# A change to a kernel

A Trainium2 kernel in raw Bass. Each change is traced through the code before it is run; then its result is given, and at the end why.

## The inputs

From the reference program:

~~~python
D_MODEL = 1024
BATCH = 1
SEQ = 1024
DEPTH = 1
DEC_BATCH = 8
DEC_SEQ = 4
PAST_LEN = 8192
PAGE_SIZE = 128
N_META = 16
CHUNK = 64
EPS = 1e-6
SSM_EXPAND = 2
D_INNER = SSM_EXPAND * D_MODEL
SSM_HEAD_DIM = 64
SSM_HEADS = D_INNER // SSM_HEAD_DIM
SSM_GROUPS = 4
SSM_STATE = 128
SSM_CONV = 4
SSM_XBC = D_INNER + 2 * SSM_GROUPS * SSM_STATE
GDN_HEADS = 8
GDN_DK = 128
GDN_DV = 128
GDN_CONV = 4
GDN_QKV = GDN_HEADS * (2 * GDN_DK + GDN_DV)
D_FF = 2816
FFN_CONV = 3
IN_SIZES = (D_INNER, SSM_XBC, SSM_HEADS, GDN_QKV, GDN_HEADS, GDN_HEADS, GDN_HEADS * GDN_DV, D_MODEL, D_MODEL)
IN_DIM = sum(IN_SIZES)
kernel_name = "hybrid_ssd_gdn_convffn_meta_step"
~~~

The reference program's inputs, by name, type and shape:

~~~text
x_prompt: float32 [1, 1024, 1024]
x_sample: float32 [8, 4, 1024]
state_ssm: float32 [1, 8, 32, 64, 128]
state_ssm_conv: float32 [1, 8, 3, 3072]
state_gdn: float32 [1, 8, 8, 128, 128]
state_gdn_conv: float32 [1, 8, 3, 3072]
state_ffn_conv: float32 [1, 8, 2, 2816]
meta_tokens: float32 [16, 1024]
norm_mix_w: float32 [1, 1024]
w_in: float32 [1, 1024, 11312]
ssm_conv_w: float32 [1, 4, 3072]
ssm_conv_b: float32 [1, 3072]
ssm_dt_bias: float32 [1, 32]
ssm_a_log: float32 [1, 32]
ssm_d: float32 [1, 32]
ssm_norm_w: float32 [1, 2048]
gdn_conv_w: float32 [1, 4, 3072]
gdn_dt_bias: float32 [1, 8]
gdn_a_log: float32 [1, 8]
gdn_norm_w: float32 [1, 128]
w_ssm_out: float32 [1, 2048, 1024]
w_gdn_out: float32 [1, 1024, 1024]
w_o: float32 [1, 1024, 1024]
norm_ffn_w: float32 [1, 1024]
w_up: float32 [1, 1024, 5632]
ffn_conv_w: float32 [1, 3, 2816]
ffn_conv_b: float32 [1, 2816]
w_down: float32 [1, 2816, 1024]
norm_f_w: float32 [1024]
~~~

## The kernel

This version passes the check below. Parts that the changes do not touch are left out, as marked.

~~~python
from contextlib import ExitStack, contextmanager
import numpy as np
import concourse.bass as bass
from concourse import mybir
ALU = mybir.AluOpType
ACT = mybir.ActivationFunctionType
AX = mybir.AxisListType.X
F32 = mybir.dt.float32
F32R = mybir.dt.float32r
BF16 = mybir.dt.bfloat16
P = 128
DM = 1024
KD = DM // P
# ... lines 14 to 33 left out
TQ, TL = TP - DEAD, T - DEAD
NTAIL = ((0, 352), (352, 352), (704, TL - 704))
# ... lines 36 to 46 left out
class Event:
    def __init__(self, nc, name, per=1):
        self.sem, self.per = nc.alloc_semaphore(name), per
    def at(self, rnd, k=None):
        return self.per * rnd + (self.per if k is None else k) + 1
    def ahead(self, rnd):
        return self.per * rnd + 1
class Loads:
    def __init__(self, nc, name, places, dmas=1, primed=0):
        self.sems = [nc.alloc_semaphore(f"{name}{i}") for i in range(places)]
        self.dmas, self.primed = dmas, primed
    def prime(self, eng):
        for s in self.sems:
            eng.sem_inc(s, self.primed)
    def at(self, rnd):
        return 16 * self.dmas * (rnd + 1) + self.primed
    def ahead(self, rnd):
        return 16 * self.dmas * rnd + self.primed
def prime(eng, *events):
    for e in events:
        eng.sem_inc(e.sem, 1)
# ... lines 68 to 71 left out
def allocator(ctx, nc):
    def sb(name, shape, dt=F32):
        return ctx.enter_context(nc.sbuf_tensor(name, shape, dt))
# ... lines 75 to 79 left out
def mix_phase(nc, d, xh, xl, scratch, sums, place, selT, tab, con, ones, w, temp, wh, wl, O, late_out):
# ... lines 81 to 83 left out
    HK, WB = KD // 2, GW[0]
# ... lines 85 to 90 left out
    with phase(nc) as ctx:
# ... lines 92 to 123 left out
        views, at = {}, 0
# ... lines 125 to 130 left out
        raw, size, soft, small, logs, adt, acc, diff, eb0, eb1, by_channel, seq_wide = views.values()
        gw, at = cut(flat, old_at, KD, 48), old_at + KD * 48
        bias, alog, rate = cut(flat, at, 48), cut(flat, at + 48, H), cut(flat, at + 48 + H, H)
        assert at + 48 + 2 * H <= old_at + XT * 3 * NB
        at = old_at + XT * 3 * NB
# ... lines 136 to 148 left out
        w_in = Loads(nc, "p_w_in", 4)
# ... lines 150 to 156 left out
        stored = Loads(nc, "p_stored", 2)
        eps_set, squared, folded, sq_used, ln_done, rstd_done, scaled = (Event(nc, f"p_{n}", k) for n, k in (
# ... lines 159 to 198 left out
        def form_ready(eng, f, b):
            if f in (0, 1, 6, X12):
                eng.wait_ge(scaled.sem, scaled.at(2 * b + (f in (6, X12)), 1 if f in (0, X12) else 2))
# ... lines 202 to 223 left out
        def _(sp):
# ... lines 225 to 228 left out
            def load(p, quarter):
                u, half = divmod(quarter, 2)
                sp.dma_start(w[:, u, HK * half:HK * (half + 1), :], d["w_in"][2 * p + u, :, HK * half:HK * (half + 1), :]).then_inc(
                    w_in.sems[quarter], 16)
# ... lines 233 to 255 left out
            def store(u, p):
                sp.wait_ge(finished[u].sem, finished[u].at(p))
                sp.dma_start(scratch[2 * tile_pair(p) + u], O[:, u, :]).then_inc(late_out if p == LASTP else stored.sems[u], 16)
# ... lines 259 to 266 left out
            for p in range(PAIRS):
# ... lines 268 to 303 left out
                if p == SELECT + 4:
                    for u in range(2):
                        sp.wait_ge(stored.sems[u], stored.at(SILU - 1))
# ... lines 307 to 319 left out
            for u in range(2):
                sp.wait_ge(stored.sems[u], stored.at(LASTP - 1))
        @block.tensor
        def _(pe):
            prime(pe, sq_used, first_product, *product, ev["product"], ev["raw_mm"], ev["sums_mm"], ev["seq_mm"], ev["turned"])
            def sums_of_squares(g):
# ... lines 326 to 328 left out
                for half in range(2):
                    if g < 2:
                        pe.wait_ge(folded.sem, folded.at(g, half + 1))
                    else:
                        pe.wait_ge(squared.sem, squared.at(g, half + 1))
                    ks = HK // 2 if g < 2 else HK
# ... lines 335 to 338 left out
            def first_unit(g, u, half):
# ... lines 340 to 343 left out
                if g == 3 and u == 0 and half == 0:
                    pe.wait_ge(rstd_done.sem, rstd_done.at(3))
# ... lines 346 to 458 left out
        def _(act):
# ... lines 460 to 463 left out
            def square(g):
                act.wait_ge(x_in.sems[g], x_in.at(0))
                for half in range(2):
                    if g:
                        act.wait_ge(sq_used.sem, sq_used.at(g - 1, half + 1))
                    act.activation(squares[half][:, :, 0:GW[g // 2]], x[:, HK * half:HK * (half + 1), columns(g // 2, g % 2)],
                                   ACT.Square).then_inc(squared.sem, 1)
            def root(g):
# ... lines 472 to 477 left out
                act.activation(roots[g][:, 0:n], roots[g][:, 0:n], ACT.Exp, scale=-0.5).then_inc(rstd_done.sem, 1)
# ... lines 479 to 486 left out
            def first_split(q):
                act.wait_ge(w_in.sems[q], w_in.at(0))
                act.activation(first_wh[q], w[:, q // 2, HK * (q % 2):HK * (q % 2 + 1), :], ACT.Copy).then_inc(first_hi.sem, 1)
            def first_finish(g):
# ... lines 491 to 494 left out
                if g == 2:
                    act.wait_ge(scaled.sem, scaled.at(3, 2))
                for u in range(2):
                    act.activation(first_out[b][u][:, h, :], first_bank(g, u), ACT.Silu).then_inc(first_silu.sem, 1)
            def split(s):
# ... lines 500 to 503 left out
                else:
                    p, j = unit_of(s)
                    if j in (A11, A12, A22):
                        quarter = {A11: 0, A12: 1, A22: 3}[j]
                        act.wait_ge(w_in.sems[quarter], w_in.at(p + 1))
# ... lines 509 to 534 left out
            def free_out(u, p):
                if p:
                    act.wait_ge(stored.sems[u], stored.ahead(p))
# ... lines 538 to 551 left out
            def negated(out, c0, n, k):
                act.wait_ge(ev["turned"].sem, ev["turned"].at(0, k))
                act.activation(tab["naccT"][0:3 * H, c0:c0 + n], gps[0:3 * H, out, 0:n], ACT.Copy, scale=-1.0).then_inc(
                    ev["nacct_done"].sem, 1)
            def gates(p, j):
# ... lines 557 to 574 left out
                if (p, j) == (GATE + 3, 5):
                    act.preload_act_table_set("natural_log_exp_and_others")
                    act.wait_ge(ev["acc_done"].sem, ev["acc_done"].at(0, 2))
                    act.activation(tab["E"][0:C, :, :], acc[0:C, :, :], ACT.Exp).then_inc(ev["decays_done"].sem, 1)
# ... lines 579 to 669 left out
        def _(dve):
# ... lines 671 to 675 left out
            def fold(g):
                n = GW[g // 2]
                for half in range(2):
                    dve.wait_ge(squared.sem, squared.at(g, half + 1))
                    dve.tensor_tensor(squares[half][:, 0:HK // 2, 0:n], squares[half][:, 0:HK // 2, 0:n],
                                      squares[half][:, HK // 2:HK, 0:n], ALU.add).then_inc(folded.sem, 1)
            def scale(g):
                cols, n = columns(g // 2, g % 2), GW[g // 2]
                dve.wait_ge(rstd_done.sem, rstd_done.at(g))
                for k in range(KD):
                    ins = dve.scalar_tensor_tensor(out=x[:, k, cols], in0=x[:, k, cols], scalar=nw[:, k:k + 1],
                                                   in1=roots[g][:, 0:n], op0=ALU.mult, op1=ALU.mult)
                    if k % HK == HK - 1:
                        ins.then_inc(scaled.sem, 1)
# ... lines 690 to 708 left out
            def join(p, k, b):
                u, half, which, n = {1: (0, 0, 0, 1), 2: (1, 1, 0, 2), 3: (1, 0, 0, 1), 4: (0, 1, 1, 2)}[k]
                if k == 1:
                    if p > CONV:
                        dve.wait_ge(stored.sems[0], stored.ahead(p))
# ... lines 714 to 716 left out
                if k == 2:
                    if p > CONV:
                        dve.wait_ge(stored.sems[1], stored.ahead(p))
# ... lines 720 to 750 left out
            def turned(out, c0, n, k):
                dve.wait_ge(ev["nacct_done"].sem, ev["nacct_done"].at(0, k))
                dve.tensor_copy(accT[0:3 * H, c0:c0 + n], gps[0:3 * H, out, 0:n]).then_inc(ev["acct_done"].sem, 1)
            def gates(p, j):
# ... lines 755 to 778 left out
                if (p, j) == (GATE + 3, 3):
                    dve.wait_ge(masks_cast.sem, masks_cast.at(0))
                    dve.wait_ge(ev["sums_mm"].sem, ev["sums_mm"].at(0, 1))
                    dve.tensor_copy(acc[0:C, 0:NC, :].rearrange("p t h -> p (t h)"), gps[0:C, 0, 0:NC * H]).then_inc(ev["acc_done"].sem, 1)
                    dve.tensor_copy(acc[0:TS, NC, :], gps[0:TS, 0, NC * H:NCH * H]).then_inc(ev["acc_done"].sem, 1)
# ... lines 784 to 786 left out
                    dve.tensor_copy(parts[0:C, :, 0, :], acc[0:C, :, :]).then_inc(ev["parts_done"].sem, 1)
                    dve.wait_ge(ev["parts_done"].sem, ev["parts_done"].at(0, 1))
                    dve.tensor_tensor(rest0[0:C, :, :], acc[0:C, :, :], parts[0:C, :, 0, :], ALU.subtract).then_inc(ev["rest_done"].sem, 1)
# ... lines 790 to 795 left out
                if (p, j) == (GATE + 4, 3):
                    dve.wait_ge(ev["decays2_done"].sem, ev["decays2_done"].at(0, 1))
                    dve.tensor_tensor(diff[0:C, 0:NC, :].rearrange("p t h -> p (t h)"), gps[0:C, 1, 0:NC * H],
                                      acc[0:C, 0:NC, :].rearrange("p t h -> p (t h)"), ALU.subtract).then_inc(ev["diff_done"].sem, 1)
# ... lines 800 to 823 left out
            def first_form(b):
                dve.wait_ge(scaled.sem, scaled.at(2 * b + 1, 1))
# ... lines 826 to 828 left out
            def third_form(b):
                second = columns(b, 1)
                dve.wait_ge(scaled.sem, scaled.at(2 * b + 1, 2))
# ... lines 832 to 904 left out
        def _(pool):
            prime(pool, S_made, *old_put, *new_got, made)
            pool.memset(ones[:, :], 1.0).then_inc(made.sem, 1)
            def sums_of(p):
                a11, a21, a22 = w[:, 0, 0:HK, :], w[:, 1, 0:HK, :], w[:, 1, HK:KD, :]
                for quarter in (0, 2, 3):
                    pool.wait_ge(w_in.sems[quarter], w_in.at(p + 1))
# ... lines 912 to 917 left out
            def last_sum(p):
                pool.wait_ge(w_in.sems[1], w_in.at(p + 1))
# ... lines 920 to 968 left out
def scan_phase(nc, d, tab, con, scratch, mixed, sums, chunk0, late_out, scan_out):
# ... lines 970 to 976 left out
    with phase(nc) as ctx:
# ... lines 978 to 988 left out
        D, X, TL = buf("D", [P, 2, 2, HG // 2, CW]), buf("X", [P, HG // 2, CW]), buf("TL", [P, HG // 2, CW])
# ... lines 990 to 1032 left out
        stored = Loads(nc, f"{tag}_stored", len(cd))
# ... lines 1034 to 1071 left out
        def at(tile, t, n=c):
            return tab[tile][0:n, bass.ds(t, 1), :].rearrange("p a m -> p (a m)")
# ... lines 1074 to 1076 left out
        def _(sp):
# ... lines 1078 to 1088 left out
            def store(t, u):
                sp.wait_ge(v_yg.sem, v_yg.at(t))
                sp.wait_ge(v_ys.sem, v_ys.at(t))
                sp.dma_start(mixed[:, :, bass.ds(t * C, C)].rearrange("m p n -> p m n"),
                                       cd[u][:, XT + GT:, :]).then_inc(scan_out if t == NC - 1 else stored.sems[u], 16)
            sp.sem_inc(loaded.sems[0], 16)
            sp.sem_inc(sums_in.sems[0], 16)
            sp.sem_inc(gates_in.sems[0], 16)
# ... lines 1097 to 1099 left out
            for i in range(NC // 2 - 1):
                for u in range(2):
# ... lines 1102 to 1104 left out
                    sp.wait_ge(stored.sems[u], stored.at(i))
                    load_gates(2 * i + u + 2, u)
            store(NC - 2, 0)
            sp.wait_ge(stored.sems[0], stored.at(NC // 2 - 1))
# ... lines 1109 to 1121 left out
            sp.wait_ge(stored.sems[1], stored.at(NC // 2 - 2))
            sp.wait_ge(stored.sems[0], stored.at(NC // 2 - 1))
            sp.wait_ge(state_out.sems[0], state_out.at(0))
        @block.tensor
        def _(pe):
# ... lines 1127 to 1145 left out
            def body(t, u, r, first, last):
# ... lines 1147 to 1357 left out
        def _(act):
# ... lines 1359 to 1390 left out
            def body(t, u, r, first, last):
# ... lines 1392 to 1494 left out
        def _(dve):
# ... lines 1496 to 1529 left out
            def body(t, u, r, first, last):
# ... lines 1531 to 1657 left out
                for hb in range(2):
                    dve.wait_ge(m_KS.sem, m_KS.at(r, hb + 1))
                    dve.wait_ge(v_vb.sem, v_vb.at(r))
                    dve.wait_ge(v_ss.sem, v_ss.at(r if last else r + 1))
# ... lines 1662 to 1700 left out
        def _(pool):
# ... lines 1702 to 1705 left out
            def body(t, u, r, first, last):
# ... lines 1707 to 1734 left out
def run_phase(nc, d, tab, con, mixed, place, states_out, scan_out):
# ... lines 1736 to 1749 left out
    with phase(nc) as ctx:
# ... lines 1751 to 1759 left out
        D, X, TL = buf("D", [P, 2, 2, HB, c]), buf("X", [P, HB, c]), buf("TL", [P, HB, c])
# ... lines 1761 to 1828 left out
        def _(sp):
# ... lines 1830 to 1841 left out
            for j in range(2 * G):
                if j == 2 * G - 2:
# ... lines 1844 to 1846 left out
                    sp.dma_start(place[:, 2, :, 0:NTAIL[0][1]], mixed[0:KD, :, DEAD:DEAD + NTAIL[0][1]].rearrange("k p n -> p k n")).then_inc(next_in, 16)
# ... lines 1848 to 2446 left out
def deep_phase(nc, tag, source, ku, nu, w_in, groups, gates, hi, lo, raw, states_out):
    CN = CQ
    ng, total, pairs = max(groups) + 1, 3 * KD * nu, KD // 2
    with phase(nc) as ctx:
# ... lines 2451 to 2456 left out
        raw_in, sg_in = Loads(nc, f"{tag}_raw_in", nu), Loads(nc, f"{tag}_sg_in", 2)
# ... lines 2458 to 2461 left out
        read, summed, hi_done, lo_done = pair("read", ng), pair("summed"), pair("hi_done"), pair("lo_done")
        block = ctx.enter_context(nc.Block())
        def steps(eng, start, body):
            for n in range(3):
                start(n)
                with eng.Fori(0, pairs - 1) as i:
                    for u in range(2):
                        body(n, 2 * i + u, u, pairs * n + i, (KD * n + 2 * i + u) * nu)
                for u in range(2):
                    body(n, KD - 2 + u, u, pairs * (n + 1) - 1, (KD * (n + 1) - 2 + u) * nu)
# ... lines 2472 to 2477 left out
        def after_next(n, m, u, rnd, s0, unit):
            on, unit_ = divmod(unit + 2, nu)
            tile, rnd_, u_ = (KD * n + m + 1, rnd + u, 1 - u) if on else (KD * n + m, rnd, u)
            return s0 + unit + 2, place(u_, unit_), raw_place(u_, unit_), (tile if ahead == nu else rnd_) + 1
        @block.sync
        def _(sp):
            for s in range(ahead):
                ring.load(sp, s, s, s)
            def body(n, m, u, rnd, s0):
                c0, cn = NTAIL[n]
                sp.wait_ge(summed[u].sem, summed[u].ahead(rnd))
                for a in range(2):
                    sp.dma_start(sg[:, u, a:a + 1, 0:cn], gates[bass.ds(m + KD * a, 1), :, DEAD + c0:DEAD + c0 + cn]
                                          .rearrange("g p n -> p g n")).then_inc(sg_in.sems[u], 16)
                for unit in range(nu):
                    s = s0 + unit
                    if isinstance(s, int) and s + ahead >= total:
                        continue
                    at = (s + ahead) % (KD * nu) if isinstance(s, int) else s + ahead - n * KD * nu
                    ring.load(sp, s + ahead, at, raw_place(u, unit))
            steps(sp, lambda n: None, body)
        @block.gpsimd
        def _(pool):
            for n, (c0, cn) in enumerate(NTAIL):
                for y in range(nu):
# ... lines 2503 to 2506 left out
                    pool.dma_start(source_of(y)[:, :, 0:cn], source[y * ku:(y + 1) * ku, :, DEAD + c0:DEAD + c0 + cn].rearrange(
                        "k p n -> p k n")).then_inc(raw_in.sems[y], 16)
        @block.tensor
        def _(pe):
            prime(pe, ring.used)
            def body(n, m, u, rnd, s0):
                cn = NTAIL[n][1]
                pe.wait_ge(read[u].sem, read[u].ahead(rnd))
                for unit in range(nu):
                    g = groups[unit]
                    pe.wait_ge(ring.lo_done.sem, ring.lo_done.at(s0 + unit))
                    for half, ks in enumerate(halves):
                        pe.wait_ge(y_lo.sem, y_lo.at(nu * n + unit, half + 1))
                        ins = ring.product(pe, place(u, unit), ps[:, ng * u + g, 0:cn],
                                           lambda k: yh[:, unit * ku + k, 0:cn], lambda k: yl[:, unit * ku + k, 0:cn],
                                           unit == 0 or groups[unit - 1] != g, unit == nu - 1 or groups[unit + 1] != g, ks)
                    ins.then_inc(ring.used.sem, 1)
            steps(pe, lambda n: None, body)
# ... lines 2525 to 2527 left out
        def _(act):
            prime(act, y_hi, *hi_done, ring.hi_done)
            def convert(n, unit):
                cn, k = NTAIL[n][1], unit * ku
                if n or unit:
                    act.wait_ge(raw_in.sems[unit], raw_in.at(n if unit else n - 1))
                if n:
                    act.wait_ge(ring.used.sem, ring.used.at((KD * n - 1) * nu + unit))
                for ks in halves:
                    act.activation(yh[:, k + ks[0]:k + ks[-1] + 1, 0:cn], source_of(unit)[:, ks[0]:ks[-1] + 1, 0:cn], ACT.Copy).then_inc(y_hi.sem, 1)
# ... lines 2538 to 2543 left out
            def body(n, m, u, rnd, s0):
                c0, cn = NTAIL[n]
                for unit in range(nu):
                    s, parts, at, loads = after_next(n, m, u, rnd, s0, unit)
                    if not (isinstance(s, int) and s >= total):
                        ring.split_hi(act, s, parts, at, loads)
                    if isinstance(m, int) and m == KD - 1 and n < 2:
                        convert(n + 1, unit)
                act.wait_ge(summed[u].sem, summed[u].at(rnd))
                if n == 0:
                    act.wait_ge(states_out, STATES_OUT)
                act.activation(hi[:, bass.ds(m, 1), c0:c0 + cn], v[:, u, :, 0:cn], ACT.Copy).then_inc(hi_done[u].sem, 1)
            steps(act, start, body)
        @block.vector
        def _(dve):
            prime(dve, y_lo, *read, *summed, *lo_done, ring.lo_done)
            def convert(n, unit):
                cn, k = NTAIL[n][1], unit * ku
                for half, ks in enumerate(halves):
                    dve.wait_ge(y_hi.sem, y_hi.at(nu * n + unit, half + 1))
                    part = slice(k + ks[0], k + ks[-1] + 1)
                    dve.tensor_tensor(yl[:, part, 0:cn], source_of(unit)[:, ks[0]:ks[-1] + 1, 0:cn],
# ... lines 2566 to 2572 left out
            def body(n, m, u, rnd, s0):
                c0, cn = NTAIL[n]
                for unit in range(nu):
                    s, parts, at, _ = after_next(n, m, u, rnd, s0, unit)
                    if not (isinstance(s, int) and s >= total):
                        ring.split_lo(dve, s, parts, at)
                    if isinstance(m, int) and m == KD - 1 and n < 2 and unit < nu - 1:
                        convert(n + 1, unit)
                dve.wait_ge(ring.used.sem, ring.used.at(end_of(s0)))
                dve.wait_ge(sg_in.sems[u], 32 * rnd + 32)
                for a in range(2):
                    dve.tensor_tensor(sg[:, u, a, 0:cn], ps[:, 2 * u + a, 0:cn], sg[:, u, a, 0:cn], ALU.mult).then_inc(read[u].sem, 1)
                dve.wait_ge(read[u].sem, read[u].at(rnd))
                dve.wait_ge(lo_done[u].sem, lo_done[u].ahead(rnd))
                dve.tensor_tensor(v[:, u, 0, 0:cn], sg[:, u, 0, 0:cn], sg[:, u, 1, 0:cn], ALU.add).then_inc(summed[u].sem, 1)
                if isinstance(m, int) and m == KD - 1 and n < 2:
                    convert(n + 1, nu - 1)
                dve.wait_ge(hi_done[u].sem, hi_done[u].at(rnd))
                if n == 0:
                    dve.wait_ge(states_out, STATES_OUT)
                dve.tensor_tensor(lo[:, bass.ds(m, 1), c0:c0 + cn], v[:, u, :, 0:cn],
                                                hi[:, bass.ds(m, 1), c0:c0 + cn].bitcast(F32), ALU.subtract).then_inc(lo_done[u].sem, 1)
            steps(dve, start, body)
HEAD = 5
def down_phase(nc, d, source, x, x2, ones, raw, head):
    CN, ku, nu = CQ, FT // 2, 2
    total, pairs, last = 3 * KD * nu, KD // 2, len(NTAIL) - 1
    with phase(nc) as ctx:
        sb = allocator(ctx, nc)
        yh, yl = sb("down_yh", [P, ku * nu, CN], F32R), sb("down_yl", [P, ku * nu, CN], F32R)
        ring = Splitter(nc, sb, "down", d["w_down"], ku, 2 * nu)
        sq, acc, rstd = (sb(f"down_{n}", [P, 2, CN]) for n in ("sq", "acc", "rstd"))
        w, eps = sb("down_nw", [P, KD]), sb("down_eps", [P, 1])
# ... lines 2606 to 2612 stand in the diff
        parts = (range(HEAD // 2 + 1), range(HEAD // 2 + 1, HEAD), range(HEAD, ku))
        head_hi, head_lo = Event(nc, "down_head_hi"), Event(nc, "down_head_lo")
# ... lines 2615 to 2620 stand in the diff
            for n in range(3):
                start(n)
                if n == 0:
                    for u in range(2):
                        body(0, u, u, 0, u * nu)
                with eng.Fori(1 if n == 0 else 0, pairs - 1) as i:
                    for u in range(2):
                        body(n, 2 * i + u, u, pairs * n + i, (KD * n + 2 * i + u) * nu)
                if n:
                    norm(n - 1)
                for u in range(2):
                    body(n, KD - 2 + u, u, pairs * (n + 1) - 1, (KD * (n + 1) - 2 + u) * nu)
            norm(last)
        @block.sync
        def _(sp):
            def load_x(n):
                c0, cn = NTAIL[n]
                sp.dma_start(x[:, :, c0:c0 + cn], x2[:, :, c0:c0 + cn]).then_inc(x_in.sems[n], 16)
            def start(n):
                if n:
                    load_x(n)
                if n == 1:
                    sp.dma_start(w[:, :], d["norm_f"]).then_inc(w_in.sems[0], 16)
            sp.dma_start(ring.raw[:, 0, HEAD:ku, :], d["w_down"][0, :, HEAD:ku, :]).then_inc(ring.loaded.sems[0], 16)
            for s in range(1, 2 * nu):
                if s == 2:
                    sp.wait_ge(ring.loaded.sems[0], ring.loaded.at(0))
                ring.load(sp, s, s, s)
            load_x(0)
            def body(n, m, u, rnd, s0):
                for unit in range(nu):
                    s = s0 + unit
                    if isinstance(s, int) and s + 2 * nu >= total:
                        continue
                    at = (s + 2 * nu) % (KD * nu) if isinstance(s, int) else s + 2 * nu - n * KD * nu
# ... lines 2656 to 2661 stand in the diff
                    sp.dma_start(d["y"][:, ks, c0:c0 + cn], x[:, ks, c0:c0 + cn]).then_inc(stored.sems[0], 16)
            steps(sp, start, body, norm)
# ... lines 2664 to 2670 stand in the diff
                    if n:
                        pool.wait_ge(y_lo.sem, y_lo.at(nu * (n - 1) + y))
                    pool.dma_start(raw[:, y, :, 0:cn], source[y * ku:(y + 1) * ku, :, c0:c0 + cn].rearrange(
                        "k p n -> p k n")).then_inc(raw_in.sems[y], 16)
            def start(n):
                if n >= 2:
                    pool.wait_ge(summed.sem, summed.at(n - 2))
                pool.memset(acc[:, n % 2, :], 0.0).then_inc(cleared.sem, 1)
                if n < last:
                    load(n + 1)
# ... lines 2681 to 2691 stand in the diff
            pe.wait_ge(head_lo.sem, head_lo.at(0))
            def body(n, m, u, rnd, s0):
                cn = NTAIL[n][1]
                pe.wait_ge(read[u].sem, read[u].ahead(rnd))
                for unit in range(nu):
                    ahead = isinstance(s0, int) and s0 + unit == 0
                    if not ahead:
                        pe.wait_ge(ring.lo_done.sem, ring.lo_done.at(s0 + unit))
                    for part, ks in enumerate(parts):
                        pe.wait_ge(y_lo.sem, y_lo.at(nu * n + unit, part + 1))
                        if ahead and ks[0] == HEAD:
                            pe.wait_ge(ring.lo_done.sem, ring.lo_done.at(0))
                        ins = ring.product(pe, unit, ps[:, u, 0:cn], lambda k: yh[:, unit * ku + k, 0:cn],
                                           lambda k: yl[:, unit * ku + k, 0:cn], unit == 0, unit == nu - 1, ks)
# ... lines 2706 to 2715 stand in the diff
            prime(act, y_hi, head_hi, ring.hi_done, ln_done, rstd_done, *squared)
            def convert(n, unit, then=lambda: None):
                cn, k = NTAIL[n][1], unit * ku
                if unit or n:
                    act.wait_ge(raw_in.sems[unit], raw_in.at(n if unit else n - 1))
                if n:
                    act.wait_ge(ring.used.sem, ring.used.at((KD * n - 1) * nu + unit))
                for part, ks in enumerate(parts):
                    act.activation(yh[:, k + ks[0]:k + ks[-1] + 1, 0:cn], raw[:, unit, ks[0]:ks[-1] + 1, 0:cn], ACT.Copy).then_inc(y_hi.sem, 1)
                    if part == 1:
                        then()
            def split_rest():
                act.wait_ge(ring.loaded.sems[0], ring.loaded.at(0))
                act.activation(ring.hi[0][:, HEAD:ku, :], ring.raw[:, 0, HEAD:ku, :], ACT.Copy).then_inc(ring.hi_done.sem, 1)
            def start(n):
                if n == 0:
# ... lines 2732 to 2736 left out
            def body(n, m, u, rnd, s0):
                c0, cn = NTAIL[n]
                for unit in range(nu):
                    s = s0 + unit + 2
                    if not (isinstance(s, int) and s >= total):
                        ring.split_hi(act, s, unit, (1 - u) * nu + unit, rnd + u + 1)
                    if isinstance(m, int) and m == KD - 1 and n < last:
                        convert(n + 1, unit)
                act.wait_ge(read[u].sem, read[u].at(rnd))
                act.wait_ge(added[u].sem, added[u].ahead(rnd))
                act.activation(sq[:, u:u + 1, 0:cn], x[:, bass.ds(m, 1), c0:c0 + cn], ACT.Square).then_inc(squared[u].sem, 1)
            def norm(n):
                cn = NTAIL[n][1]
                if n == 0:
                    act.wait_ge(eps_set.sem, eps_set.at(0))
                act.wait_ge(summed.sem, summed.at(n))
                act.wait_ge(rstd_done.sem, rstd_done.ahead(n))
                if n >= 2:
                    act.wait_ge(scaled.sem, scaled.at(n - 2))
                act.activation(rstd[:, n % 2, 0:cn], pn[:, n % 2, 0:cn], ACT.Ln, bias=eps[:, 0:1],
                               scale=1.0 / DM).then_inc(ln_done.sem, 1)
                act.wait_ge(ln_done.sem, ln_done.at(n))
                act.activation(rstd[:, n % 2, 0:cn], rstd[:, n % 2, 0:cn], ACT.Exp, scale=-0.5).then_inc(rstd_done.sem, 1)
            steps(act, start, body, norm)
        @block.vector
        def _(dve):
            prime(dve, y_lo, head_lo, ring.lo_done, eps_set, scaled, *read)
            dve.memset(eps[:, :], EPS).then_inc(eps_set.sem, 1)
            def convert(n, unit, then=lambda: None):
                cn, k = NTAIL[n][1], unit * ku
                for part, ks in enumerate(parts):
                    dve.wait_ge(y_hi.sem, y_hi.at(nu * n + unit, part + 1))
                    at = slice(k + ks[0], k + ks[-1] + 1)
                    dve.tensor_tensor(yl[:, at, 0:cn], raw[:, unit, ks[0]:ks[-1] + 1, 0:cn],
# ... lines 2771 to 2781 left out
                                      ALU.subtract).then_inc(head_lo.sem, 1)
                    convert(0, 0, split_rest)
                    convert(0, 1, lambda: ring.split_lo(dve, 1, 1, 1))
            def body(n, m, u, rnd, s0):
                c0, cn = NTAIL[n]
                for unit in range(nu):
                    s = s0 + unit + 2
                    if not (isinstance(s, int) and s >= total):
                        ring.split_lo(dve, s, unit, (1 - u) * nu + unit)
                    if isinstance(m, int) and m == KD - 1 and n < last:
                        convert(n + 1, unit)
                dve.wait_ge(ring.used.sem, ring.used.at(s0 + nu - 1))
                dve.wait_ge(x_in.sems[n], x_in.at(0))
                xv = x[:, bass.ds(m, 1), c0:c0 + cn]
                dve.tensor_tensor(xv, xv, ps[:, u:u + 1, 0:cn], ALU.add).then_inc(read[u].sem, 1)
            def norm(n):
# ... lines 2798 to 2804 stand in the diff
def feed_phase(nc, d, m_flat, X, ffn, x2, ones, head):
    UW, UP = 2 + TQ + 6 * NB, TQ + 6 * NB
    HK, WB = KD // 2, UH[1]
    LASTP = FT - 1
    WO = 4 * KD
    A11, A12, S2, S1, S3, A22, S4 = range(7)
    half_ffn = FT // 2
    with phase(nc) as ctx:
        sb = allocator(ctx, nc)
        ah, al = sb("u_ah", [P, 7, HK, UH[0]], F32R), sb("u_al", [P, 7, HK, UH[0]], F32R)
        n = 7 * HK * UH[1]
        bh, bl = (m_flat[:, i * n:(i + 1) * n].rearrange("p (f k n) -> p f k n", k=HK, n=UH[1]) for i in range(2))
        fh, fl = (ah, bh), (al, bl)
        mh, ml = (m_flat[:, i * KD * TL:(i + 1) * KD * TL].rearrange("p (k n) -> p k n", n=TL) for i in range(2))
        x = X[:, :].rearrange("p (k n) -> p k n", n=TL)
# ... lines 2820 to 2828 left out
        pn = ctx.enter_context(nc.psum_tensor("u_pn", [P, 2, 512], F32))
        U_flat = U[:, :, :].rearrange("p a n -> p (a n)")
        sq = U_flat[:, 0:4 * WB].rearrange("p (g u n) -> p g u n", u=2, n=WB)
        acc = U_flat[:, 4 * WB:8 * WB].rearrange("p (g n) -> p g n", n=WB)
        roots = Y[:, 0:4 * WB].rearrange("p (g n) -> p g n", n=WB)
        assert 8 * WB <= 2 * UW and 4 * WB <= UW
        def pair(name, per=1):
            return [Event(nc, f"u_{name}{u}", per) for u in range(2)]
        w_in, x_in, nw_in = Loads(nc, "u_w_in", 4), Loads(nc, "u_x_in", 4), Loads(nc, "u_nw_in", 1)
        consts_in, stored, new_out = Loads(nc, "u_consts_in", 1, 3), Loads(nc, "u_stored", 1), Loads(nc, "u_new_out", 1)
        x2_out, first_in = Loads(nc, "u_x2_out", 4), Loads(nc, "u_first_in", 1, 3)
        unit_done, added_x, summed = Event(nc, "u_unit_done"), Event(nc, "u_added_x", 2), Event(nc, "u_summed")
        squared, sq_added, cleared = Event(nc, "u_squared", 2), Event(nc, "u_sq_added", 2), Event(nc, "u_cleared")
        eps_set, ln_done, rstd_done, scaled = (Event(nc, f"u_{n}", k) for n, k in (
            ("eps_set", 1), ("ln_done", 1), ("rstd_done", 1), ("scaled", 2)))
        T_made, form_hi, form_lo = Event(nc, "u_T_made"), Event(nc, "u_form_hi"), Event(nc, "u_form_lo")
        S_made, w_hi, w_lo = Event(nc, "u_S_made", 4), Event(nc, "u_w_hi"), Event(nc, "u_w_lo")
        product, copied, joined = pair("product", 7), pair("copied", 3), pair("joined", 4)
        first_tap, tap, silu, gated = (Event(nc, f"u_{n}", k) for n, k in (
            ("first_tap", 1), ("tap", W3 - 1), ("silu", 1), ("gated", 1)))
        old_put, new_got, zero = Event(nc, "u_old_put"), Event(nc, "u_new_got"), Event(nc, "u_zero")
# ... lines 2850 to 2852 left out
        def columns(b, half):
            return slice(UC[b] + half * UH[b], UC[b] + (half + 1) * UH[b])
# ... lines 2855 to 2864 left out
        def weights_ready(eng, s):
            if s < WO:
                t, half = divmod(s, 2)
                eng.wait_ge(w_in.sems[2 * (t % 2) + half], w_in.at(t // 2))
                return
            p, j = divmod(s - WO, 7)
            if j in (A11, A12, A22):
                eng.wait_ge(w_in.sems[{A11: 0, A12: 1, A22: 3}[j]], w_in.at(KD + p))
# ... lines 2873 to 2880 left out
        def form_of(f, b):
            top, bottom = slice(0, HK), slice(HK, KD)
# ... lines 2883 to 2887 left out
        def form_ready(eng, f, b):
            if f in (0, 1, 6):
                eng.wait_ge(scaled.sem, scaled.at(2 * b + (f == 6), 1 if f == 0 else 2))
# ... lines 2891 to 2901 left out
        def _(sp):
            def load_wo(t, half):
                sp.dma_start(w[:, t % 2, HK * half:HK * (half + 1), :], d["w_o"][t % KD, :, HK * half:HK * (half + 1), :]).then_inc(
                    w_in.sems[2 * (t % 2) + half], 16)
            def load(p, quarter):
                u, half = divmod(quarter, 2)
                sp.dma_start(w[:, u, HK * half:HK * (half + 1), :], d["w_up"][2 * p + u, :, HK * half:HK * (half + 1), :]).then_inc(
                    w_in.sems[quarter], 16)
# ... lines 2910 to 2939 left out
            def store(p):
                sp.wait_ge(gated.sem, gated.at(p))
                sp.dma_start(ffn[p], Y[:, 0:TL]).then_inc(stored.sems[0], 16)
            cn = NTAIL[0][1]
            for p in range(FT):
# ... lines 2945 to 2957 left out
                if p == half_ffn + 2:
# ... lines 2959 to 2961 left out
                    sp.wait_ge(stored.sems[0], stored.at(half_ffn - 1))
                    sp.dma_start(head, d["w_down"][0, :, 0:HEAD, :]).then_inc(first_in.sems[0], 16)
                    sp.dma_start(first[:, 0, :, 0:cn], ffn[0:half_ffn, :, 0:cn].rearrange("k p n -> p k n")).then_inc(first_in.sems[0], 16)
            sp.wait_ge(stored.sems[0], stored.at(LASTP - 1))
# ... lines 2966 to 2971 left out
            sp.wait_ge(stored.sems[0], stored.at(LASTP))
            sp.wait_ge(new_out.sems[0], new_out.at(0))
        @block.tensor
        def _(pe):
# ... lines 2976 to 2988 left out
            def sums(g):
# ... lines 2990 to 2993 left out
                pe.matmul(pn[:, g % 2, 0:n], ones[:, :], acc[:, g, 0:n], start=True, stop=True).then_inc(summed.sem, 1)
# ... lines 2995 to 3043 left out
        def _(act):
# ... lines 3045 to 3053 left out
            def square(t):
                for gi in range(2):
# ... lines 3056 to 3059 left out
                    act.activation(sq[:, gi, t % 2, 0:UH[g // 2]], x[:, t % KD, group(g)], ACT.Square).then_inc(squared.sem, 1)
            def root(g):
# ... lines 3062 to 3064 left out
                act.wait_ge(summed.sem, summed.at(g))
                act.activation(roots[:, g, 0:n], pn[:, g % 2, 0:n], ACT.Ln, bias=eps[:, 0:1], scale=1.0 / DM).then_inc(ln_done.sem, 1)
                act.wait_ge(ln_done.sem, ln_done.at(g))
                act.activation(roots[:, g, 0:n], roots[:, g, 0:n], ACT.Exp, scale=-0.5).then_inc(rstd_done.sem, 1)
# ... lines 3069 to 3083 left out
            def tap_first(p):
                act.wait_ge(joined[1].sem, joined[1].at(p, 3))
                act.wait_ge(old_put.sem, old_put.at(p))
                if p:
                    act.wait_ge(stored.sems[0], stored.at(p - 1))
# ... lines 3089 to 3144 left out
        def _(dve):
# ... lines 3146 to 3160 left out
            def scale(g):
# ... lines 3162 to 3165 left out
                dve.wait_ge(rstd_done.sem, rstd_done.at(g))
                for k in range(KD):
                    ins = dve.scalar_tensor_tensor(out=x[:, k, cols], in0=x[:, k, cols], scalar=nw[:, k:k + 1],
                                                   in1=roots[:, g, 0:n], op0=ALU.mult, op1=ALU.mult)
                    if k % HK == HK - 1:
                        ins.then_inc(scaled.sem, 1)
# ... lines 3172 to 3176 left out
            def first_form(b):
                dve.wait_ge(scaled.sem, scaled.at(2 * b + 1, 1))
# ... lines 3179 to 3181 left out
            def third_form(b):
                second = columns(b, 1)
                dve.wait_ge(scaled.sem, scaled.at(2 * b + 1, 2))
# ... lines 3185 to 3294 left out
            dve.wait_ge(summed.sem, summed.at(3))
# ... lines 3296 to 3311 left out
        def _(pool):
            prime(pool, S_made, sq_added, cleared, old_put, new_got)
            pool.memset(acc[:, :, :], 0.0).then_inc(cleared.sem, 1)
            pool.wait_ge(cleared.sem, cleared.at(0))
            def sum_squares(t):
                for gi in range(2):
                    g = 2 * (t // KD) + gi
                    n = UH[g // 2]
                    pool.wait_ge(squared.sem, squared.at(t, gi + 1))
                    if t % KD:
                        pool.wait_ge(sq_added.sem, sq_added.at(t - 1, gi + 1))
                    pool.tensor_tensor(acc[:, g, 0:n], acc[:, g, 0:n], sq[:, gi, t % 2, 0:n], ALU.add).then_inc(sq_added.sem, 1)
            def sums_of(p):
                a11, a21, a22 = w[:, 0, 0:HK, :], w[:, 1, 0:HK, :], w[:, 1, HK:KD, :]
                for quarter in (0, 2, 3):
                    pool.wait_ge(w_in.sems[quarter], w_in.at(KD + p))
# ... lines 3328 to 3333 left out
            def last_sum(p):
                pool.wait_ge(w_in.sems[1], w_in.at(KD + p))
# ... lines 3336 to 3350 left out
            pool.wait_ge(summed.sem, summed.at(3))
# ... lines 3352 to 3360 left out
def tail_phases(nc, d, ones, scratch, mixed, place, to_merge, states_out):
    def left(ctx, name, shape, dt=F32):
        return ctx.enter_context(nc.sbuf_tensor(name, shape, dt))
    def right(ctx, name, shape, dt=F32):
        return ctx.enter_context(nc.sbuf_tensor(name, shape, dt, side="right"))
# ... lines 3366 to 3399 left out
def program(nc, d):
# ... lines 3401 to 3403 left out
    with nc.cleanup_on_exit(), ExitStack() as whole:
        states_out, to_merge = nc.alloc_semaphore("states_out"), ExitStack()
        late_out, scan_out = nc.alloc_semaphore("late_out"), nc.alloc_semaphore("scan_out")
        ones = allocator(whole, nc)("c_ones", [P, P])
# ... lines 3408 to 3410 left out
            con["ones"], con["selT"] = ones, sb("c_selT", [P, H, C], BF16)
# ... lines 3412 to 3449 left out
    at = np.cumsum([0, DI, XT * P, HS, GT * P, HG, HG, HG * P, DM, DM])
# ... lines 3451 to 3461 left out
        "w_in": weight_tiles(np.concatenate([xbc, qkv, z, gate, mg_s, mg_g], 1)),
# ... lines 3463 to 3498 left out
~~~

## The check

Each version is built for the chip and then run in the instruction-level simulator with its race detector on. The run must end, and the outputs must be finite and agree with the reference within bounds. A version can fail by a data race, a semaphore race, a deadlock, NaN or inf, wrong values, a read of memory that it has not written, or a refusal by the build. The simulator fills memory that was never written with NaN and refuses most reads of bytes that still belong to an earlier tile.

## Change 1, to the kernel above

~~~diff
--- before.py
+++ after.py
@@ -2606,7 +2606,7 @@
         ps = ctx.enter_context(nc.psum_tensor("down_ps", [P, 2, 512], F32))
         pn = ctx.enter_context(nc.psum_tensor("down_pn", [P, 2, 512], F32))
         x_in = Loads(nc, "down_x_in", len(NTAIL))
-        raw_in, w_in, stored = Loads(nc, "down_raw_in", nu), Loads(nc, "down_nw_in", 1), Loads(nc, "down_stored", 1, 2 * len(NTAIL))
+        raw_in, w_in, stored = Loads(nc, "down_raw_in", nu), Loads(nc, "down_nw_in", 1), Loads(nc, "down_stored", 1, 2 * len(NTAIL) + 1)
         def pair(name):
             return [Event(nc, f"down_{name}{u}") for u in range(2)]
         y_hi, y_lo = Event(nc, "down_y_hi", 3), Event(nc, "down_y_lo", 3)
@@ -2615,6 +2615,8 @@
         eps_set, cleared, summed, ln_done, rstd_done = (Event(nc, f"down_{n}") for n in (
             "eps_set", "cleared", "summed", "ln_done", "rstd_done"))
         scaled = Event(nc, "down_scaled", KD)
+        OWN = KD - 2
+        half_scaled, pool_scaled = Event(nc, "down_half_scaled", KD - OWN), Event(nc, "down_pool_scaled", KD - OWN)
         read, squared, added = pair("read"), pair("squared"), pair("added")
         block = ctx.enter_context(nc.Block())
         def steps(eng, start, body, norm):
@@ -2656,6 +2658,14 @@
                     ring.load(sp, s + 2 * nu, at, u * nu + unit)
             def norm(n):
                 c0, cn = NTAIL[n]
+                if n == last:
+                    for ks in (slice(0, OWN // 2), slice(OWN // 2, OWN), slice(OWN, KD)):
+                        if ks.stop == KD:
+                            sp.wait_ge(pool_scaled.sem, pool_scaled.at(0))
+                        else:
+                            sp.wait_ge(scaled.sem, scaled.at(n, ks.stop))
+                        sp.dma_start(d["y"][:, ks, c0:c0 + cn], x[:, ks, c0:c0 + cn]).then_inc(stored.sems[0], 16)
+                    return
                 for half in range(2):
                     ks = slice(KD // 2 * half, KD // 2 * (half + 1))
                     sp.wait_ge(scaled.sem, scaled.at(n, KD // 2 * (half + 1)))
@@ -2664,7 +2674,7 @@
             sp.wait_ge(stored.sems[0], stored.at(0))
         @block.gpsimd
         def _(pool):
-            prime(pool, cleared, *added)
+            prime(pool, cleared, half_scaled, pool_scaled, *added)
             def load(n):
                 c0, cn = NTAIL[n]
                 for y in range(nu):
@@ -2681,11 +2691,25 @@
                 pool.wait_ge(cleared.sem, cleared.at(n))
             def body(n, m, u, rnd, s0):
                 cn = NTAIL[n][1]
+                if isinstance(m, int) and m == KD - 1:
+                    pool.wait_ge(summed.sem, summed.at(n))
+                    pool.sem_inc(added[1].sem, 1)
+                    return
                 pool.wait_ge(squared[u].sem, squared[u].at(rnd))
                 pool.wait_ge(added[1 - u].sem, added[1 - u].at(rnd) if u else added[1 - u].ahead(rnd))
                 pool.tensor_tensor(acc[:, n % 2, 0:cn], acc[:, n % 2, 0:cn], sq[:, u, 0:cn], ALU.add).then_inc(added[u].sem, 1)
             pool.dma_start(raw[:, 1, ku - 1, 0:NTAIL[0][1]], source[FT - 1, :, 0:NTAIL[0][1]]).then_inc(raw_in.sems[1], 16)
-            steps(pool, start, body, lambda n: None)
+            def norm(n):
+                if n < last:
+                    return
+                c0, cn = NTAIL[n]
+                pool.wait_ge(w_in.sems[0], w_in.at(0))
+                pool.wait_ge(rstd_done.sem, rstd_done.at(n))
+                for k in range(OWN, KD):
+                    pool.tensor_tensor(x[:, k, c0:c0 + cn], x[:, k, c0:c0 + cn], rstd[:, n % 2, 0:cn], ALU.mult).then_inc(half_scaled.sem, 1)
+                    pool.wait_ge(half_scaled.sem, half_scaled.at(0, k - OWN + 1))
+                    pool.tensor_scalar(x[:, k, c0:c0 + cn], x[:, k, c0:c0 + cn], w[:, k:k + 1], None, ALU.mult).then_inc(pool_scaled.sem, 1)
+            steps(pool, start, body, norm)
         @block.tensor
         def _(pe):
             prime(pe, ring.used, summed)
@@ -2706,10 +2730,13 @@
                     ins.then_inc(ring.used.sem, 1)
             def norm(n):
                 cn = NTAIL[n][1]
-                pe.wait_ge(added[1].sem, added[1].at(pairs * (n + 1) - 1))
+                rnd = pairs * (n + 1) - 1
                 if n >= 2:
                     pe.wait_ge(ln_done.sem, ln_done.at(n - 2))
-                pe.matmul(pn[:, n % 2, 0:cn], ones[:, :], acc[:, n % 2, 0:cn], start=True, stop=True).then_inc(summed.sem, 1)
+                pe.wait_ge(added[0].sem, added[0].at(rnd))
+                pe.matmul(pn[:, n % 2, 0:cn], ones[:, :], acc[:, n % 2, 0:cn], start=True, stop=False)
+                pe.wait_ge(squared[1].sem, squared[1].at(rnd))
+                pe.matmul(pn[:, n % 2, 0:cn], ones[:, :], sq[:, 1, 0:cn], start=False, stop=True).then_inc(summed.sem, 1)
             steps(pe, lambda n: None, body, norm)
         @block.scalar
         def _(act):
@@ -2798,7 +2825,7 @@
                 c0, cn = NTAIL[n]
                 dve.wait_ge(w_in.sems[0], w_in.at(0))
                 dve.wait_ge(rstd_done.sem, rstd_done.at(n))
-                for k in range(KD):
+                for k in range(OWN if n == last else KD):
                     dve.scalar_tensor_tensor(out=x[:, k, c0:c0 + cn], in0=x[:, k, c0:c0 + cn], scalar=w[:, k:k + 1],
                                              in1=rstd[:, n % 2, 0:cn], op0=ALU.mult, op1=ALU.mult).then_inc(scaled.sem, 1)
             steps(dve, start, body, norm)
~~~

### Trace

1. Hunks in order.
   - `stored` goes from 6 to 7 DMAs.
   - `OWN = KD - 2` = 6, with new events `half_scaled` and `pool_scaled`, each of per 2.
   - SP's `norm` for `n == last` stores k 0–2, 3–5 and 6–7 of `x`.
   - GpSimd primes the two new events.
   - GpSimd's `body` at an integer `m == KD - 1` no longer adds `sq[:, 1]` into `acc`. It waits on `summed`, then raises `added[1]` by one.
   - GpSimd gains a `norm` that scales `x[:, 6:8]` in the last tail.
   - PE's `norm` makes two matmuls into `pn[:, n % 2]`, from `acc` and from `sq[:, 1]`, waiting on `added[0]` and `squared[1]`.
   - DVE's `norm` scales only 6 channels in the last tail.

2. Store count. `norm(0)` and `norm(1)` issue two DMAs each and the last issues three: 2 + 2 + 3 = 7. `stored.at(0)` = 16 * 7 = 112, which equals 7 increments of 16. The final wait is met exactly by all stores.

3. New scaling on GpSimd. `x`, `rstd` and `w` are also read by DVE in its scaling, and no operand is `pn` or `ps`, so no PSUM operand reaches GpSimd. `half_scaled.at(0, 1)` = 2: prime 1 plus the first multiply. The second multiply takes it to 3 = `at(0, 2)`. SP's `pool_scaled.at(0)` = 0 + 2 + 1 = 3: prime plus two. The values fit. DVE writes k 0–5 and GpSimd writes k 6–7, so the scaled bytes are disjoint. The addition into `x[:, 6:8]` by DVE comes before `rstd_done` through `read`, the squares, `summed` and the root.

4. SP's `scaled` thresholds in the last tail. `scaled` has per KD = 8, so `at(2, 3)` = 16 + 3 + 1 = 20 and `at(2, 6)` = 23. DVE's 8 + 8 + 6 increments plus prime reach 23. Both waits can be met.

5. PE's accumulation. The `acc` matmul has `start=True, stop=False` and the `sq` matmul has `start=False, stop=True`, both over the same columns of the same bank. The Trainium skill's PSUM page states that the first matmul clears the bits and writes, and the next adds where the bit is set, so the sum is right once both run. `added[0].at(rnd)` covers the u = 0 addition of m = 6. That addition itself waits for `added[1].ahead(rnd)`, so it follows the m = 5 addition. The data are complete.

6. Does the new `pool.wait_ge(summed.sem, summed.at(n))` come at a place where `summed` can still arrive? `steps` decides it. For n = 0 it runs `start(0)`, bodies m = 0 and 1, the loop for i = 1, 2, then bodies m = 6 and 7. There is no norm, because `if n:` is false. For n = 1 it runs `start(1)`, the loop for i = 0, 1, 2 (m = 0 to 5), and only then `norm(0)`. So PE raises `summed` for tail 0 only after its six bodies m = 0..5 of tail 1.

7. GpSimd at n = 0, m = 7: u = 1, rnd = 3. `summed.at(0)` = 2. PE primes `summed` to 1, and the only printed increment is in PE's `norm`. GpSimd stands there until PE's `norm(0)`. Up to then `added[1]` holds prime 1 plus rounds 0, 1 and 2, which is 4. Round 3's increment is now `pool.sem_inc(added[1].sem, 1)`, placed after that wait.

8. ACT in tail 1. Body m = 0 has u = 0, rnd = pairs * 1 + 0 = 4. It waits `added[0].ahead(4)` = 5. GpSimd's m = 6 body of tail 0 gave round 3 of `added[0]`: 1 + 4 = 5, so it passes. Body m = 1 has u = 1, rnd = 4, and waits `act.wait_ge(added[u].sem, added[u].ahead(rnd))` = 5 on `added[1]`, which is 4. ACT stops there until GpSimd gets past its wait.

9. Can PE reach `norm(0)` with ACT stopped at m = 1 of tail 1? ACT's body splits weights for `s = s0 + unit + 2`, with nu = 2, one tile ahead. Tile m = 1 of tail 1 has s0 = (8 + 1) * 2 = 18, so before its blocked wait ACT has split s = 20 and 21, which is tile m = 2. The split of s = 22 and 23 (m = 3) stands in ACT's body m = 2, behind the blocked wait in the same instruction stream.

10. PE's body m = 3 of tail 1 has s0 = 22 and waits `pe.wait_ge(ring.lo_done.sem, ring.lo_done.at(s0 + unit))`. `ahead` only excuses unit 0 of the whole run. `ring.lo_done` for s = 22 comes from DVE's `split_lo` in its body m = 2. The body of `Splitter` is left out, but the low part is the raw weight minus the high part, and `ring.hi_done` is primed as its event. Even setting DVE's side aside, PE's product for s = 22 needs the high half that ACT never makes. Thus PE cannot run m = 3, 4 or 5, and `norm(0)` follows m = 5.

11. The cycle closes: GpSimd waits for `summed` = 2 from PE; PE waits for the split of s = 22, which ACT's m = 2 body begins; ACT waits for `added[1]` = 5, which GpSimd raises after its wait. Could another increment of `added[1]` break it? The printed ones are the prime and GpSimd's body alone, and GpSimd is the stalled engine. Before the change, GpSimd raised `added[1]` for round 3 upon `squared[1]`, which needs no progress by PE into the next tail; that is the link the new wait turned around.

12. Remaining places. In the last tail, `norm(last)` follows the bodies with no further body between, but GpSimd's m = 7 wait for tail 2 would be harmless, since PE goes straight on. Tail 1 has the same fault as tail 0. The moved `pe.wait_ge(ln_done...)` still precedes the write to `pn`. Neither changes the outcome.

13. Could something fail earlier? During tail 0, everything up to m = 7 runs as before the change, and the new GpSimd scaling and the two-matmul norm come after the stall. No new allocation is made beyond two semaphores, and the operands raise no visible build rule. The stall depends on program order and counts, not timing, so it is met on every schedule. The forecast is a hang in the down phase, at tail 1 m = 3 on PE, m = 1 on ACT and tail 0 m = 7 on GpSimd.

Verdict before the run: it deadlocks (chance of passing: 3 in 100).

### Result

The version deadlocked.

~~~text
DeadlockException: Deadlock detected!
simulate(): machine quiescent with 5 timeline(s) still parked — deadlock:
  Core 0: DVE waits for ACT, ACT waits for PL, PL waits for PE, PE waits for DVE.
  The program has branches, so an instruction said to be still to come may never run.
  Core 0: DVE is stuck at I-39964 (RegisterAlu, just before kernel.py:2438): down_w_hi (Sem107) is 23 and must be >= 24. ACT I-39636 (Activation, kernel.py:2432) adds 1 on each pass of its loop, and ACT is stuck in that loop at I-40326; 13 more instructions would add to it.
  Core 0: ACT is stuck at I-40326 (FusedRegOps, just before kernel.py:2774): down_added1 (Sem134) is 4 and must be >= 5. PL I-38279 (EventSemaphore, just before kernel.py:2688) would add 1, but PL is stuck at it; 4 more instructions would add to it.
  Core 0: PL is stuck at I-38279 (EventSemaphore, just before kernel.py:2688): down_summed (Sem123) is 1 and must be >= 2. PE I-39001 (Matmult, kernel.py:2739) would add 1, but comes 72 instructions after I-38921, where PE is stuck; 2 more instructions would add to it.
  Core 0: PE is stuck at I-38921 (EventSemaphore, just before kernel.py:2444): down_w_lo (Sem108) is 23 and must be >= 24. DVE I-39966 (TensorTensor, kernel.py:2438) adds 1 on each pass of its loop, and DVE is stuck in that loop at I-39964; 13 more instructions would add to it.
  ... the rest is left out
~~~

## Trying a fix

Step 11 found this cycle. The message agrees: `down_added1` is 4 of 5 on ACT, `down_summed` 1 of 2 on GpSimd, `down_w_hi` 23 of 24 on DVE, `down_w_lo` 23 of 24 on PE. Only the last tail has no later bodies before its norm.

~~~diff
--- before.py
+++ after.py
@@ -2692,5 +2692,5 @@
             def body(n, m, u, rnd, s0):
                 cn = NTAIL[n][1]
-                if isinstance(m, int) and m == KD - 1:
+                if n == last and isinstance(m, int) and m == KD - 1:
                     pool.wait_ge(summed.sem, summed.at(n))
                     pool.sem_inc(added[1].sem, 1)
@@ -2734,4 +2734,8 @@
                 if n >= 2:
                     pe.wait_ge(ln_done.sem, ln_done.at(n - 2))
+                if n < last:
+                    pe.wait_ge(added[1].sem, added[1].at(rnd))
+                    pe.matmul(pn[:, n % 2, 0:cn], ones[:, :], acc[:, n % 2, 0:cn], start=True, stop=True).then_inc(summed.sem, 1)
+                    return
                 pe.wait_ge(added[0].sem, added[0].at(rnd))
                 pe.matmul(pn[:, n % 2, 0:cn], ones[:, :], acc[:, n % 2, 0:cn], start=True, stop=False)
~~~

Tails 0 and 1 again add the last square on GpSimd, so `added[1]` reaches 5 without PE, and their norm reads `acc` alone. The last tail keeps both matmuls and the shared scaling; its `added[0]`, `squared[1]` and `summed` waits need nothing behind them. Each norm still raises `summed` once, and no memory is added. The remaining risk is in the last tail's scaling on GpSimd and its three stores; their counts and ordering fit. Chance of passing: 91 in 100.

The patched version passed the check.

The run confirms that the cycle is gone and that the last tail's two matmuls, shared scaling and three stores pass the check; the patched version was not run on a chip. The patch cures the fault and gives up the two-matmul norm in tails 0 and 1. "without PE" is false: `squared[1]` waits for `read[1]`, hence for PE's products; only PE's norm is not needed. The last tail's `pool.sem_inc(added[1].sem, 1)` serves no printed wait.

## Why change 1 failed

The rule comes from the code: an engine's stream stops at a wait, so a release placed behind it must not be needed for the result it waits for. Before the change, GpSimd's last addition in a tail raised `added[1]` after waiting only for `squared[1]` and `added[0]`. Both come from the bodies of the same tail, so ACT got `sq[:, 1]` back whenever PE ran its norm. A chip would hang too, since the waits and counts are in the program itself.

The trace in hindsight. Step 11 decided it, on the counts of steps 6 to 10, which hold; the message shows the same cycle in four links, with DVE between PE and ACT. Steps 9 and 10 rested on the left-out body of `Splitter`; the message settles that doubt, with DVE waiting on the high half and PE on the low. The patch covers tail 1, where step 12 found the same fault, with the same condition `n == last`. Step 12 also called GpSimd's wait in tail 2 harmless, and the patched version keeps that wait and passed. It also keeps the seven stores of step 2, the GpSimd scaling of step 3, the store thresholds of step 4 and, in the last tail, the two matmuls of step 5.

To carry over. When a release of a buffer is moved behind another engine's later result, place that result in the shared loop order and check that every engine whose work the result needs can do that work without the release. Here the norm of each tail but the last runs inside the next tail.
